# A change to a kernel

A Trainium2 kernel in raw Bass. Each change is traced through the code before it is run; then its result is given, and at the end why.

## The inputs

From the reference program:

~~~python
D_MODEL = 1024
BATCH = 1
SEQ = 256
DEPTH = 2
CHUNK = 64
N_BRANCH = 3
POOL_GROUPS = 4
POOL_GW = 128
POOL_W = POOL_GROUPS * POOL_GW
POOL_WINDOWS = (2, 4, 8, 16)
ML_HEADS = 4
ML_DH = 128
ML_W = ML_HEADS * ML_DH
CONV_W = 4
FOX_HEADS = 8
FOX_DH = 64
FOX_W = FOX_HEADS * FOX_DH
Q_BLOCK = 128
D_FF = 2816
N_EXPERTS = 8
TOP_K = 2
D_FF_EXPERT = 3584
MOE_BLOCK = 128
NORM_EPS = 1e-6
IN_SIZES = (POOL_W, ML_W, ML_W, ML_W, ML_W, ML_HEADS, ML_HEADS, FOX_W, FOX_W, FOX_W, FOX_HEADS, N_BRANCH * D_MODEL)
IN_W = sum(IN_SIZES)
N_DENSE = (DEPTH + 1) // 2
N_MOE = DEPTH // 2
DEPTH_2 = 1
HEAD_DIM = 64
RWKV_HEADS = 6
RWKV_W = RWKV_HEADS * HEAD_DIM
D_DECAY_LORA = 64
D_AAA_LORA = 64
D_GATE_LORA = 128
RWKV_SPLITS = (RWKV_W, RWKV_W, RWKV_W, D_DECAY_LORA, D_AAA_LORA, D_GATE_LORA)
RWKV_COLS = sum(RWKV_SPLITS)
GN_EPS = 64e-5
NSA_Q_HEADS = 6
NSA_KV_GROUPS = 2
NSA_Q_PER_KV = NSA_Q_HEADS // NSA_KV_GROUPS
NSA_W = NSA_Q_HEADS * HEAD_DIM
NSA_N_BRANCH = 3
CMP_LEN = 32
def setup_inputs(seed=0):
    out = dict(first_inputs(seed))
    for name, value in second_inputs(seed + 1).items():
        if name != "x":
            out[name + "_2"] = value
    return out
def setup_inputs(seed=0):
    import zlib
    import numpy as np
    out = dict(_drawn_inputs(seed))
    spreads = {}
    factors = {'ml_b_i': 64.0,
     'post_mix_norm_2': 3.577,
     'pre_ffn_norm_2': 3.566,
     'post_ffn_norm_2': 18.462,
     'rw_k_k_2': 27.071,
     'rw_k_a_2': 4.239,
     'rw_gn_w_2': 4.492,
     'rw_gn_b_2': 5.612,
     'cmp_pe_k_2': 64.0,
     'cmp_pe_v_2': 8.0,
     's5_lam_re_2': 64.0,
     's5_lam_im_2': 26.096,
     's5_log_dt_2': 27.136,
     's5_b_re_2': 37.088,
     's5_b_im_2': 36.808,
     's5_c_re_2': 35.6,
     's5_c_im_2': 36.2,
     'conv_b_2': 3.63,
     'ple_norm_2': 35.787}
    for name, (base, spread) in spreads.items():
        noise = np.random.default_rng([zlib.crc32(name.encode()), seed]).standard_normal(out[name].shape)
        drawn = base * np.exp(spread * noise) if base else spread * noise
        out[name] = __import__('jax').numpy.asarray(drawn.astype(out[name].dtype))
    for name, factor in factors.items():
        out[name] = (out[name] * factor).astype(out[name].dtype)
    return out
~~~

## The kernel

This version passes the check below. Parts that the changes do not touch are left out, as marked.

~~~python
from contextlib import ExitStack
import numpy as np
import concourse.bass as bass
from concourse import mybir
F32 = mybir.dt.float32
I32 = mybir.dt.int32
ALU = mybir.AluOpType
ACT = mybir.ActivationFunctionType
AX = mybir.AxisListType
P = 128
T = 256
TT = T // P
D = 1024
# ... lines 14 to 21 left out
FOX_HEADS, FOX_DH = 8, 64
# ... lines 23 to 25 left out
N_EXPERTS, D_FFE = 8, 3584
RW_HEADS, HD, RW_W = 6, 64, 384
# ... lines 28 to 38 left out
        self.sem, self.n = sem, 0
    def on(self, ins, by=1):
        ins.then_inc(self.sem, by)
        self.n += by
        return ins
# ... lines 44 to 46 left out
    def step(self, ins, signal=None):
# ... lines 48 to 52 left out
class Machine:
# ... lines 54 to 57 left out
        sem = lambda name: ctx.enter_context(nc.semaphore(name))
# ... lines 59 to 75 left out
        self.bank = [ctx.enter_context(nc.psum_tensor(f"bank{i}", [P, 512], F32)) for i in range(8)]
# ... lines 77 to 131 left out
    def mm(self, pe, out, lhsT, rhs, start, stop, signal=None, **kw):
        ins = pe.matmul(out, lhsT, rhs, start=start, stop=stop, **kw)
        if signal is not None:
            signal.on(ins)
        elif self.owed:
            ins.then_inc(self.slabs_used, self.owed)
            self.used += self.owed
            self.owed = 0
        return ins
    def settle(self, pe, signal):
        pe.wait_ge(signal.sem, signal.n)
        if self.owed:
            pe.sem_inc(self.slabs_used, self.owed)
            self.used += self.owed
            self.owed = 0
# ... lines 147 to 230 left out
    m.xT = m.sb("xT", [P, KD, T])
# ... lines 232 to 375 left out
def par(m, name, at=0, j=0, n=1):
    t, r = m.at[(name, at)]
    return m.param[:, t, r + j:r + j + n]
def rmsnorm(m, src, dst, name, l=0, tmp=None, add_to=None, tiles=KD, width=D, extra=None):
    nc = m.nc
    with ExitStack() as ctx:
# ... lines 382 to 384 left out
        with nc.Block() as block:
            @block.scalar
            def _(act):
                act.activation(sq[:], src, ACT.Square).then_inc(sq_ready.sem, 1)
                act.wait_ge(sum_ready.sem, 1)
                act.activation(rstd[:], m.bank[7][:, 0:T // 4], ACT.Sqrt, scale=1.0 / width, bias=m.eps[:, 0:1]).then_inc(root_ready.sem, 1)
# ... lines 391 to 466 left out
def first_projections(m, l, jobs, put, small_loads):
    nc = m.nc
    pairs = [(key, q, last) for key in jobs for q, last in ((0, False), (2, True))]
    with ExitStack() as ctx:
# ... lines 471 to 474 left out
        with nc.Block() as block:
# ... lines 476 to 498 left out
            def _(act):
                for h in range(0 if l else 2):
                    act.activation(m.hT[:, 4 * h:4 * h + 4, :], m.xT[:, 4 * h:4 * h + 4, :], ACT.Square).then_inc(sq_ready.sem, 1)
                act.wait_ge(sum_ready.sem, 1)
                act.activation(rstd[:], m.bank[7][:, 0:T // 4], ACT.Sqrt, scale=1.0 / D, bias=m.eps[:, 0:1]).then_inc(root_ready.sem, 1)
# ... lines 504 to 506 left out
            def _(v):
                k_ = Engine(v, vchain.sem)
                for k in range(0 if l else KD):
                    v.tensor_scalar(xg[:, k, :], m.xT[:, k, :], par(m, "mix_norm_g", l, k), None, ALU.mult).then_inc(xg_ready.sem, 1)
# ... lines 511 to 574 left out
        bank = m.bank[6 + i % 2]
# ... lines 576 to 603 left out
        bank = self.m.bank[6 + i % 2]
# ... lines 605 to 665 left out
def local_mixers(m, l, u, cs, dT, wgrp, wsm, y_pool, raw, qk, mv, mo, fq, gi, gf, ff):
    nc = m.nc
    with ExitStack() as ctx:
# ... lines 669 to 675 left out
        with nc.Block() as block:
# ... lines 677 to 709 left out
            def _(act):
# ... lines 711 to 717 left out
                act.activation(ex[0:4, 0, :], ab[0:4, 0, :], ACT.Exp, scale=-1.0).then_inc(exp_ready.sem, 1)
                act.activation(ex[0:8, 1, :], ab[0:8, 1, :], ACT.Exp, scale=-1.0).then_inc(exp_ready.sem, 1)
# ... lines 720 to 728 left out
                for i in range(2):
                    act.wait_ge(pair_ready.sem, i + 3)
                    act.activation(fq[:, 2 * i:2 * i + 2, :], m.bank[(7, 0)[i]][:].rearrange("p (c n) -> p c n", c=2), ACT.Copy,
                                   scale=FOX_DH ** -0.5)
            @block.vector
            def _(v):
# ... lines 735 to 784 left out
                for g in range(4):
                    v.tensor_scalar(y_pool[:, g, :], half(5 + g // 2, g % 2), par(m, "pool_scale", l, g), None, ALU.mult)
# ... lines 787 to 790 left out
def mlstm(m, l, ctx, qk, mv, mo, gi, gf, y_ml, fill):
# ... lines 792 to 805 left out
    with nc.Block() as block:
        @block.vector
        def _(v):
# ... lines 809 to 828 left out
            def norm(i):
# ... lines 830 to 832 left out
                k.step(v.scalar_tensor_tensor(out=h[:, b, :], in0=h[:, b, :], scalar=par(m, "ml_norm_g", l, i),
# ... lines 834 to 851 left out
        def _(act):
            def weights(i):
                b = i % 2
                act.wait_ge(e_ready.sem, i + 1)
                act.activation(floor[:, b, :], m.bank[0 + b][:, T:2 * T], ACT.Exp, scale=-1.0).then_inc(floor_ready.sem, 1)
# ... lines 857 to 863 left out
            for i in range(ML_HEADS):
# ... lines 865 to 869 left out
                act.activation(sq[:, b, :], h[:, b, :], ACT.Square).then_inc(sq_ready.sem, 1)
                fill.move(act)
                act.wait_ge(ms_ready.sem, i + 1)
                act.activation(rs[:, b, :], m.bank[b][:, 0:T], ACT.Sqrt, scale=1.0 / ML_DH,
# ... lines 874 to 920 left out
def attention(m, name, ctx, heads, put, fill=None, early=None):
    nc = m.nc
    n = len(heads)
    S = m.sb(f"S_{name}", [P, 2, 384], ctx=ctx)
# ... lines 925 to 928 left out
    sc_ready, vchain, s_ready, max_ready, x_ready, p_ready, pt_ready, pt_out, o_ready, o_out = m.signals(10)
# ... lines 930 to 934 left out
    with nc.Block() as block:
        @block.tensor
        def _(pe):
            def scores(i):
# ... lines 939 to 949 left out
                ins.then_inc(sc_ready.sem, 1)
# ... lines 951 to 976 left out
        def _(v):
            k = Engine(v, vchain.sem)
            def soften(i):
                b = i % 2
                v.wait_ge(sc_ready.sem, i + 1)
# ... lines 982 to 1034 left out
class Router:
# ... lines 1036 to 1043 left out
    def clear(self, g, k):
        k.step(g.memset(self.w, 0.0))
        k.step(g.memset(self.count, 0.0))
        k.step(g.memset(self.count[:, N_EXPERTS:N_EXPERTS + 1], 1.0))
# ... lines 1048 to 1067 left out
def merge(m, l, ctx, y_fox, gates, br, router):
# ... lines 1069 to 1071 left out
    added, sq_done, xg_done, sums_ready, part_out, tok_ready, root_ready, turned = m.signals(8)
    part_sums = m.sb(f"part_sums_{l}", [P, T], ctx=ctx) if router else None
    with m.nc.Block() as block:
        @block.tensor
        def _(pe):
            def sums(q):
# ... lines 1078 to 1081 left out
                for k in (2 * q, 2 * q + 1):
                    for c, w, x in ((k % 4, router.w[:, k, :], m.hT), ((k + 2) % 4, router.count, router.sq)):
                        end = k == KD - 1 and x is router.sq
                        m.mm(pe, m.bank[0][32 * c:32 * c + 32, 0:T], w, x[:, k, :], q == 0, q == 3, sums_ready if end else None,
# ... lines 1086 to 1090 left out
            for i in range(KD):
# ... lines 1092 to 1094 left out
                for k in range(4):
                    m.mm(pe, m.bank[i % 4][:, 0:T], w[:, k, i % 4 * P:(i % 4 + 1) * P], y_fox[:, k, :], k == 0, k == 3,
# ... lines 1097 to 1099 left out
            for q in range(4):
                w = m.slab(pe, (l, "out", q // 2))
                for h in range(2):
                    for k in range(KD):
# ... lines 1104 to 1106 left out
                        m.mm(pe, m.bank[4 + q][:, h * T:(h + 1) * T], w[:, k, c:c + P], merged[:, k, :], k == 0, k == KD - 1,
# ... lines 1108 to 1112 left out
            if not router:
                m.settle(pe, pair_ready)
            else:
                sums(3)
                pe.wait_ge(added.sem, 2)
# ... lines 1118 to 1120 left out
                for t in range(TT):
                    m.mm(pe, m.bank[1][:, 16 * t:16 * t + 9], part_sums[:, t * P:(t + 1) * P], router.fold[:, 0:9], True, True,
# ... lines 1123 to 1127 left out
        def _(act):
# ... lines 1129 to 1133 left out
            for q in range(4):
                act.wait_ge(added.sem, q + 1)
                act.activation(squares[:, 2 * q:2 * q + 2, :], m.xT[:, 2 * q:2 * q + 2, :], ACT.Square).then_inc(sq_done.sem, 1)
            if router:
                act.wait_ge(tok_ready.sem, 1)
                act.activation(router.r, m.bank[1][:, 0:32].rearrange("p (t n) -> p t n", t=TT)[:, :, N_EXPERTS], ACT.Sqrt,
                               scale=1.0 / D, bias=m.eps[:, 0:1]).then_inc(root_ready.sem, 1)
# ... lines 1141 to 1145 left out
        def _(v):
# ... lines 1147 to 1163 left out
            for q in range(4):
                v.wait_ge(pair_ready.sem, q + 1)
                ins = v.tensor_tensor(m.xT[:, 2 * q:2 * q + 2, :], m.xT[:, 2 * q:2 * q + 2, :],
                                      m.bank[4 + q][:].rearrange("p (c n) -> p c n", c=2), ALU.add)
                k.step(ins, added)
                for c in (2 * q, 2 * q + 1):
                    to = m.hT if router else m.kept
                    v.tensor_scalar(to[:, c, :], m.xT[:, c, :], par(m, "ffn_norm_g", l, c), None, ALU.mult)\
                        .then_inc(xg_done.sem, 1)
            if router:
# ... lines 1174 to 1177 left out
                for t in range(TT):
                    ins = v.scalar_tensor_tensor(out=router.lg[:, t, :], in0=m.bank[1][:, 16 * t:16 * t + N_EXPERTS],
# ... lines 1180 to 1182 left out
        def _(sp):
            if router:
                sp.dma_start(router.w[:, :, 0:N_EXPERTS], m.a["moe_w_router"][0].rearrange("(k p) e -> p k e", p=P))\
# ... lines 1186 to 1189 left out
def embed(m, pe, i, bank, signal=None):
    w = m.slab(pe, ("2", "ple"))
    for h in range(2):
        for k in range(PLE // P):
            m.mm(pe, m.bank[bank][:, h * T:(h + 1) * T], w[:, k, (2 * i + h) * P:(2 * i + h + 1) * P], m.ple_T[:, k, :],
                 k == 0, k == PLE // P - 1, signal if h == 1 and k == PLE // P - 1 else None)
def gated_ffn(m, name, norm, l, keys, act_tile, act_tile_v, tail, extra_bufs, post=None, extra=None):
# ... lines 1197 to 1200 left out
    with ExitStack() as ctx:
# ... lines 1202 to 1210 left out
        with nc.Block() as block:
            @block.tensor
            def _(pe):
                slab = lambda which, f: m.slab(pe, (keys[which], f // 4 * 512))
                def down(f):
                    pe.wait_ge(act_ready.sem, f + 1)
                    w = slab(2, f)
                    for c in range(KD):
                        signal = down_done if c == KD - 1 else tail_ready if f == nf - 1 and c % 2 else None
                        m.mm(pe, m.bank[4 + c // 2][:, (c % 2) * T:(c % 2 + 1) * T], w[:, f % 4, c * P:(c + 1) * P],
# ... lines 1221 to 1226 left out
                for f in range(nf):
# ... lines 1228 to 1231 left out
                    for h in range(2):
                        w = slab(h, f)
                        for k in range(KD):
                            if post and f == 0 and h == 0:
                                pe.wait_ge(xg_ready.sem, k + 1)
                            m.mm(pe, m.bank[f % 4][:, h * T:(h + 1) * T], w[:, k, (f % 4) * P:(f % 4 + 1) * P],
# ... lines 1238 to 1259 left out
                if post:
                    pe.wait_ge(p_in.sem, 1)
                    embed(m, pe, 0, 2)
                    for q in range(4):
                        pe.wait_ge(last_sq.sem, q + 1)
                        for c in (2 * q, 2 * q + 1):
                            for j in range(4):
                                m.mm(pe, m.bank[0][32 * j:32 * j + 32, 0:T // 4], m.ones[:, 0:32], xg[:, c, 64 * j:64 * j + 64],
# ... lines 1268 to 1274 left out
                m.settle(pe, down_done)
            @block.scalar
            def _(act_e):
                k = Engine(act_e, achain.sem)
                root = lambda n: act_e.activation(rstd[:], m.bank[7][:, 0:T // 4], ACT.Sqrt, scale=1.0 / D,
# ... lines 1280 to 1282 left out
                for c in range(KD if post else 0):
                    act_e.wait_ge(x_ready.sem, c // 2 + 1)
                    act_e.activation(xg[:, c, :], m.xT[:, c, :], ACT.Copy, scale=par(m, norm, l, c)).then_inc(xg_ready.sem, 1)
                    act_e.activation(m.hT[:, c, :], m.xT[:, c, :], ACT.Square).then_inc(sq_ready.sem, 1)
# ... lines 1287 to 1292 left out
                for q in range(0 if post else 4):
                    act_e.wait_ge(h_out.sem, q + 1)
                    act_e.activation(m.hT[:, 2 * q:2 * q + 2, :], m.xT[:, 2 * q:2 * q + 2, :], ACT.Square)
                if post:
# ... lines 1297 to 1299 left out
                    for q in range(4):
                        act_e.wait_ge(h_out.sem, q + 1)
                        last_sq.on(act_e.activation(xg[:, 2 * q:2 * q + 2, :], m.hT[:, 2 * q:2 * q + 2, :], ACT.Square))
                    act_e.wait_ge(last_sums.sem, 1)
                    last_root.on(act_e.activation(rstd[:], m.bank[0][:, 0:T // 4], ACT.Sqrt, scale=1.0 / D, bias=m.eps[:, 0:1]))
            @block.vector
            def _(v):
# ... lines 1307 to 1314 left out
                if post:
                    for c in range(0, KD, 2):
                        two, x = raw[:, 0, :].rearrange("p (a n) -> p a n", a=2), m.xT[:, c:c + 2, :]
# ... lines 1318 to 1336 left out
                for q in range(4):
# ... lines 1338 to 1344 left out
                    else:
                        k.step(ins, h_out)
                        for c in (2 * q, 2 * q + 1):
                            v.tensor_scalar(xg[:, c, :], m.xT[:, c, :], par(m, "mix_norm_g", 1, c), None, ALU.mult)
# ... lines 1349 to 1358 left out
def dense_ffn(m):
# ... lines 1360 to 1369 left out
    def tail(v, q, ps):
        return v.tensor_tensor(m.xT[:, 2 * q:2 * q + 2, :], m.xT[:, 2 * q:2 * q + 2, :], ps, ALU.add)
    gated_ffn(m, "ffn", "ffn_norm_g", 0, ("ffg", "ffu", "ffd"), silu, times_up, tail, [])
def conv_ffn(m):
    m.ahead = 10 ** 6
    nf = D_FF // P
    def tap(j, f):
        r = j * 2 * nf + f
        return par(m, "conv_w_2", 0, r) if r < P else par(m, "conv_w_2", P, r - P)
    def bias(f):
        return par(m, "conv_b_2", 0, f) if f < nf else par(m, "conv_b_2", nf, f - nf)
# ... lines 1381 to 1405 left out
LAST = N_EXPERTS - 1
NO_ROW = LAST * CAP
def waves(e):
    return WAVES if e < N_EXPERTS - 1 else (WAVES[0], (16, 11))
def plan_experts(m):
    a = m.a
    for e in range(N_EXPERTS):
# ... lines 1413 to 1421 left out
class Experts:
    def __init__(self, m, ctx):
# ... lines 1424 to 1447 left out
        self.spread = sb("spread", [P, 2, N_EXPERTS + 1, T])
        self.steps = sb("steps", [1, 3 * N_STEPS + 1], I32)
        self.sel = sb("sel", [P, TT, CAP])
        self.selT = sb("selT", [P, GRP, T])
# ... lines 1452 to 1455 left out
        self.ye = sb("ye", [P, GRP, T])
        self.stepf = sb("steps_f", [1, 3 * N_STEPS + 1])
        self.ids = sb("ids", [1, 2, N_EXPERTS])
        self.active, self.rank = sb("active", [1, N_EXPERTS]), sb("rank", [1, N_EXPERTS])
        self.eq = sb("eq", [1, N_EXTRA, N_EXPERTS])
        self.job = sb("job", [1, N_EXTRA])
class Prepared:
# ... lines 1463 to 1536 left out
    def vector(self, v, part):
# ... lines 1538 to 1541 left out
        if part == 0:
            v.tensor_copy(LR, par(m, "s5_lam_re_2", 0, 0, NT))
            k.step(v.tensor_copy(LI, par(m, "s5_lam_im_2", 0, 0, NT)))
# ... lines 1545 to 1591 left out
class Routes:
    def __init__(self, m, x, ctx):
# ... lines 1594 to 1598 left out
        self.diag = x.selT[:, 0:TT, 0:P]
    def start(self):
        self.vchain, self.gchain, self.consts, self.mask_ready, self.pos_ready, self.e_ready, self.top_ready, self.h_out, \
            self.first_sel, self.diag_ready, self.rb_ready, self.rb_out = self.m.signals(12)
# ... lines 1603 to 1609 stand in the diff
    w_in, some_ready, pair_ready, sig_ready, hid_ready, down_done, step_added, steps_ready = m.signals(8)
    index_ready, token_ready, pchain = m.signals(3)
    picked, brought = (Signal(x) for x in m.fetch)
    written, zero_ready, zero_in, pairs_ready, weighed = m.signals(5)
# ... lines 1614 to 1621 left out
    with nc.Block() as block:
        @block.tensor
        def _(pe):
            def locate(e):
                pe.wait_ge(token_ready.sem, 1)
                pe.wait_ge(sel_ready.sem, e)
                for t in range(TT):
                    m.mm(pe, m.bank[4][:, 0:CAP], x.token[:, t, :], x.sel[:, t, :], t == 0, t == TT - 1,
                         gath if t == TT - 1 else None)
            def gather(e):
                for g in range(GRP):
                    for t in range(TT):
                        for cg in range(4):
                            end = g == GRP - 1 and t == TT - 1 and cg == 3
                            m.mm(pe, m.bank[4 + g // 2][32 * cg:32 * cg + 32, (g % 2) * T:(g % 2 + 1) * T],
                                 x.sel[:, t, 32 * g:32 * g + 32], x.h_tok[:, t, cg * T:(cg + 1) * T], t == 0 and g % 2 == 0,
                                 t == TT - 1, gath if end else None, skip_group_check=True)
            def expand(key, e, w, banks, ready, q0=0, q1=KD // 2):
                nb = waves(e)[w][1]
                for q in range(q0, q1):
                    s = m.slab(pe, (key, e, w, q))
                    for kk in range(2):
                        k = 2 * q + kk
                        for g in range(GRP):
                            for cg in range(4):
                                end = k == KD - 1 and g == GRP - 1 and cg == 3
                                m.mm(pe, banks[g][32 * cg:32 * cg + 32, 0:32 * nb], x.he[:, e % 2, g, k, :],
                                     chunk(s[:, kk, :], cg, nb), k == 0, k == KD - 1, ready if end else None,
                                     skip_group_check=True)
                    m.done_with_slab()
            def contract(e, w):
                nb = waves(e)[w][1]
                for b in range(nb):
                    s = m.slab(pe, ("ed", e, w, b // 4))
                    for g in range(GRP):
                        for cg in range(4):
                            first, last = w == 0 and b == 0, w == 1 and b == nb - 1
                            end = last and g == GRP - 1 and cg == 3
                            m.mm(pe, DN[g // 2][32 * cg:32 * cg + 32, (g % 2) * T:(g % 2 + 1) * T], x.actT[w][:, g, b, :],
                                 s[:, b % 4, cg * T:(cg + 1) * T], first and g % 2 == 0, last, d_done if end else None,
# ... lines 1662 to 1664 left out
            def bring():
                pe.wait_ge(weighed.sem, 2)
                for t in range(TT):
                    for c in range(KD):
                        ins = pe.transpose(SC[c // 2][:, c % 2 * T + t * P:c % 2 * T + (t + 1) * P],
# ... lines 1670 to 1676 stand in the diff
                    for g in range(GRP):
# ... lines 1678 to 1684 stand in the diff
                    e = (n % 2) * 4 + j
                    m.mm(pe, DN[j // 2][:, (j % 2) * T:(j % 2 + 1) * T], m.onehot[0:8, e, :], x.rowT[:, n // 2, :], True, True,
                         sp_ready if j == 3 else None)
            pe.wait_ge(rt.consts.sem, 1)
# ... lines 1689 to 1700 left out
            for i, src in enumerate((x.pos, x.g)):
                for t in range(TT):
                    c = i * T + t * P
                    m.mm(pe, m.bank[6][0:8, c:c + P], src[:, t, :], m.ident[:], True, True,
                         rows_ready if i == 1 and t == 1 else None)
            for t in range(TT):
                m.mm(pe, m.bank[7][:, t * P:(t + 1) * P], m.ones[:], rt.diag[:, t, :], True, True, rt.rb_ready if t else None)
            for e in range(N_EXPERTS):
# ... lines 1709 to 1737 left out
                if e + 1 < N_EXPERTS:
                    locate(e + 1)
                if e == LAST:
# ... lines 1741 to 1748 stand in the diff
                    for k in range(KD):
                        ins = pe.matmul(m.bank[b][:, 0:T], w[:, k, :], m.hT[:, k, :], start=k == 0, stop=k == KD - 1)
                ins.then_inc(pair_ready.sem, 1)
                pe.wait_ge(hid_ready.sem, i + 1)
                for q in range(KD):
# ... lines 1754 to 1759 stand in the diff
                act.wait_ge(sp_ready.sem, n + 1)
                for j in range(2):
                    ins = act.activation(x.spread[:, n // 2, (n % 2) * 4 + 2 * j:(n % 2) * 4 + 2 * j + 2, :],
                                         DN[j][:].rearrange("p (e n) -> p e n", e=2), ACT.Copy)
                ins.then_inc(sp_out.sem, 1)
            for q in range(4):
                part = x.h_tok[:, q // 2, :].rearrange("p (c b r) -> p b c r", c=4, r=32)[:, q % 2 * 4:q % 2 * 4 + 4]
                act.activation(part, m.bank[2 + q][:].rearrange("p (b c r) -> p b c r", c=4, r=32), ACT.Copy,
                               scale=router.r[:, q // 2:q // 2 + 1]).then_inc(rt.h_out.sem, 1)
# ... lines 1769 to 1776 left out
            for e in range(N_EXPERTS):
                if e:
                    act.wait_ge(d_done.sem, e)
                    if e >= 2:
                        act.wait_ge(written.sem, 64 * (e - 1))
                    act.activation(x.ye[:, 0:2, :], DN[0][:].rearrange("p (g n) -> p g n", g=2), ACT.Copy).then_inc(ye_ready.sem, 1)
                    act.wait_ge(ye_ready.sem, 2 * e)
                    for cg in range(4):
                        act.dma_start(x.y_rows[(e - 1) * CAP:e * CAP, cg * T:(cg + 1) * T].rearrange("(g r) n -> r g n", r=32),
                                      x.ye[32 * cg:32 * cg + 32]).then_inc(written.sem, 16)
# ... lines 1787 to 1799 left out
            act.wait_ge(d_done.sem, N_EXPERTS)
            act.wait_ge(written.sem, 64 * LAST)
            act.activation(x.ye[:, 0:2, :], DN[0][:].rearrange("p (g n) -> p g n", g=2), ACT.Copy).then_inc(ye_ready.sem, 1)
# ... lines 1803 to 1806 left out
        def _(v):
# ... lines 1808 to 1824 left out
            def combine(e):
                v.wait_ge(d_done.sem, e + 1)
                if e:
                    v.wait_ge(written.sem, 64 * e)
                v.tensor_copy(x.ye[:, 2, :], DN[1][:, 0:T]).then_inc(ye_ready.sem, 1)
# ... lines 1830 to 1832 left out
                for g in range(GRP):
                    ins = v.scalar_tensor_tensor(out=x.selT[:, g, :], in0=x.spread[:, 0, e, :], scalar=x.slot[:, g:g + 1],
# ... lines 1835 to 1855 left out
                k.step(v.tensor_scalar(x.h_tok[:, t, :], x.h_tok[:, t, :], x.pair_g[:, t, 0:1], None, ALU.mult))
                k.step(v.scalar_tensor_tensor(out=x.h_tok[:, t, :], in0=x.second, scalar=x.pair_g[:, t, 1:2], in1=x.h_tok[:, t, :],
                                              op0=ALU.mult, op1=ALU.add), weighed)
            def add(n):
# ... lines 1860 to 1866 stand in the diff
                nf = D_FFE // P
                v.memset(x.rank[:], 1.0)
                k.step(v.tensor_scalar(x.active[:], x.count[:], float(CAP), None, ALU.is_gt))
                k.step(v.tensor_tensor_scan(x.rank[:], x.rank[:], x.active[:], 0.0, ALU.mult, ALU.add))
                jn = x.ids[:, 0, 0:N_EXTRA].rearrange("p (j a) -> p j a", a=1).broadcast_to([1, N_EXTRA, N_EXPERTS])
# ... lines 1872 to 1878 left out
                k.step(v.tensor_scalar(x.stepf[:, 3 * N_STEPS:], x.rank[:, N_EXPERTS - 1:], float(nf), 1.0, ALU.mult, ALU.add))
                v.tensor_copy(x.steps[:], x.stepf[:]).then_inc(steps_ready.sem, 1)
                v.tensor_scalar(x.spread[:, 0, N_EXPERTS, :], x.spread[:, 0, N_EXPERTS - 1, :], -1.0, float(2 * CAP - 1),
                                ALU.mult, ALU.add)
                v.tensor_copy(x.spread[:, 1, N_EXPERTS, :], x.spread[:, 1, N_EXPERTS - 1, :])
# ... lines 1884 to 1919 left out
            for e in range(N_EXPERTS):
# ... lines 1921 to 1925 left out
                for w, (b0, nb) in enumerate(waves(e)):
# ... lines 1927 to 1939 left out
                    if w == 0 and e + 1 < N_EXPERTS:
# ... lines 1941 to 1944 left out
                if e + 1 < N_EXPERTS:
                    located(e + 1)
                if e == LAST:
                    add(1)
                if e + 1 < N_EXPERTS:
                    gathered(e + 1)
# ... lines 1951 to 1957 stand in the diff
                v.scalar_tensor_tensor(out=x.some, in0=one(0), scalar=float(CAP), in1=one(1), op0=ALU.is_ge,
                                       op1=ALU.mult).then_inc(some_ready.sem, 1)
                v.wait_ge(pair_ready.sem, i + 1)
                v.wait_ge(some_ready.sem, i * 2 + 1)
                v.tensor_tensor(x.some, x.some, m.bank[5][:, 0:T], ALU.mult).then_inc(some_ready.sem, 1)
                v.wait_ge(sig_ready.sem, i + 1)
                v.wait_ge(some_ready.sem, i * 2 + 2)
                v.tensor_tensor(x.hidden, x.some, x.most, ALU.mult).then_inc(hid_ready.sem, 1)
                v.wait_ge(down_done.sem, i + 1)
                for q in range(4):
# ... lines 1968 to 1973 stand in the diff
            k.step(g.memset(rt.tri[:], 1.0))
            k.step(g.affine_select(out=rt.tri[:], in_=rt.tri[:], compare_op=ALU.is_gt, fill=0.0, base=0,
                                   pattern=[[1, P]], channel_multiplier=-1))
            k.step(g.iota(x.iota[:], pattern=[[1, CAP]], base=0, channel_multiplier=0,
# ... lines 1978 to 1982 left out
            for i in range(2):
                k.step(g.iota(x.ids[:, i, :], pattern=[[1, N_EXPERTS]], base=1 - i, channel_multiplier=0,
                              allow_small_or_imprecise_dtypes=True))
            k.step(g.memset(x.stepf[:], 0.0))
            k.step(g.memset(x.stepf[:, 0:1], float(N_EXPERTS)))
            k.step(g.memset(x.stepf[:, N_STEPS:N_STEPS + 1], float(N_EXPERTS - 1)))
# ... lines 1989 to 2002 left out
            for e in range(1, N_EXPERTS):
# ... lines 2004 to 2009 left out
            g.wait_ge(he_ready.sem, N_EXPERTS)
# ... lines 2011 to 2018 left out
        def _(sp):
# ... lines 2020 to 2027 left out
            sp.wait_ge(at_ready.sem, half * N_EXPERTS)
            sp.wait_ge(weighed.sem, 2)
            sp.wait_ge(prep.masks_done.sem, 1)
            sp.sem_inc(step_added.sem, 1)
            with sp.Fori(0, count(sp)) as i:
                e = sp.value_load(x.steps[0:1, bass.ds(i + N_STEPS, 1)], min_val=0, max_val=N_EXPERTS - 1)
                f = sp.value_load(x.steps[0:1, bass.ds(i + 2 * N_STEPS, 1)], min_val=0, max_val=D_FFE // P - 1)
                sp.wait_ge(step_added.sem, i + 1)
# ... lines 2036 to 2056 left out
class Second:
# ... lines 2058 to 2094 left out
    def project(self):
# ... lines 2096 to 2099 left out
        xg1, xg, sq1, sq2 = slot(5, 0, KD, T), self.gates[:, 0:KD, :], mixT, rw[:, 0:KD, :]
# ... lines 2101 to 2111 left out
        with ExitStack() as ctx:
# ... lines 2113 to 2123 left out
            xg_ready, xg1_ready, squared, sum_ready, root_ready, rsum_ready, spread, h_done, bc_turned, bc_out = m.signals(10)
            moved = lambda eng, key, n: eng.wait_ge(rota.out.sem, at[key] + n)
            with m.nc.Block() as block:
                @block.tensor
                def _(pe):
                    def feature(key, c, n=P, src=m.hT, each=None):
                        w, b = m.slab(pe, ("2", key)), rota.bank(pe)
                        for i in range(KD):
                            if each:
                                pe.wait_ge(each.sem, i + 1)
                            m.mm(pe, b[0:n, 0:T], w[:, i, c:c + n], src[:, i, :], i == 0, i == KD - 1,
                                 rota.ready if i == KD - 1 else None)
                    def sums(sq, b):
                        for i in range(KD):
                            for j in range(4):
                                m.mm(pe, m.bank[b][32 * j:32 * j + 32, 0:T // 4], m.ones[:, 0:32], sq[:, i, 64 * j:64 * j + 64],
                                     i == 0, i == KD - 1, sum_ready if i == KD - 1 and j == 3 else None)
                    def tokens(key, c, t, each=None):
                        w, b = m.slab(pe, ("2", key)), rota.bank(pe)
                        for i in range(KD):
                            if each:
                                pe.wait_ge(each.sem, i + 1)
                            m.mm(pe, b[:, 0:P], m.hT[:, i, t * P:(t + 1) * P], w[:, i, c:c + P], i == 0, i == KD - 1,
# ... lines 2147 to 2158 left out
                    pe.wait_ge(squared.sem, 2)
                    sums(sq1, 7)
                    pe.wait_ge(squared.sem, 4)
                    sums(sq2, 6)
# ... lines 2163 to 2243 left out
                    m.settle(pe, rota.ready)
                @block.scalar
                def _(act):
                    def copy(dst, n=P, w=T, scale=1.0):
                        b = rota.take(act)
                        rota.out.on(act.activation(dst, b[0:n, 0:w], ACT.Copy, scale=scale))
                    def raw_in(n):
                        if n >= 4:
                            act.wait_ge(shifted.sem, n - 3)
                        copy(raw[:, n % 4, 1:])
# ... lines 2254 to 2261 stand in the diff
                    root_ready.on(act.activation(r2, rsum, ACT.Sqrt, scale=1.0 / D, bias=m.eps[:, 0:1]))
                    act.wait_ge(spread.sem, 1)
                    for h in range(2):
                        root_ready.on(act.activation(rs[:, h, :], m.bank[6][:, h * T:(h + 1) * T], ACT.Copy))
# ... lines 2266 to 2269 left out
                    bc_out.on(act.activation(self.CT[2], m.bank[4][:, T:2 * T].rearrange("p (a n) -> p a n", a=2), ACT.Copy,
                                             scale=-1.0))
# ... lines 2272 to 2280 left out
                    act.activation(t1, kk, ACT.Square).then_inc(sq_ready.sem, 1)
# ... lines 2282 to 2294 left out
                    for j in range(3):
                        copy(q[:, j, :], scale=HD ** -0.5)
# ... lines 2297 to 2304 left out
                    for p in range(3):
                        b = rota.take(act)
                        rota.out.on(act.activation(sw[:, p, :], b[:, 0:T], ACT.Sigmoid, bias=par(m, "rw_w0_2", 0, p)))
                        b = rota.take(act)
                        rota.out.on(act.activation(av[:, p, :], b[:, 0:T], ACT.Sigmoid, bias=par(m, "rw_a0_2", 0, p)))
# ... lines 2310 to 2316 left out
                    act.activation(t1, t1, ACT.Exp, scale=-1.0).then_inc(exps.sem, 1)
# ... lines 2318 to 2331 left out
                def _(v):
                    s = Engine(v, vchain.sem)
                    def shift(j, key, n):
# ... lines 2335 to 2337 left out
                        s.step(v.scalar_tensor_tensor(out=rw[:, j, :], in0=rw[:, j, :], scalar=par(m, "shift_mu_2", 0, j),
                                                      in1=raw[:, b, 1:T + 1], op0=ALU.mult, op1=ALU.add), shifted)
                    for i in range(KD):
                        xg_ready.on(v.tensor_scalar(xg[:, i, :], m.xT[:, i, :], par(m, "final_norm_g", 0, i),
                                                    par(m, "pre_mix_norm_2", 0, i), ALU.mult, ALU.mult))
                    for i in range(KD):
                        xg1_ready.on(v.tensor_scalar(xg1[:, i, :], m.xT[:, i, :], par(m, "final_norm_g", 0, i), None, ALU.mult))
# ... lines 2345 to 2357 left out
                    for i in range(KD):
                        h_done.on(v.tensor_tensor(m.hT[:, i, :], xg[:, i, :], rs[:, 0, :], ALU.mult))
                        if i in (3, 5, 7):
                            j = i // 2 - 1
# ... lines 2362 to 2367 stand in the diff
                    for j in range(3):
                        shift(3 + j, "k", j)
                    for p in range(3):
                        ins = v.tensor_scalar(kk[:, p, :], k[:, p, :], par(m, "rw_k_k_2", 0, p), None, ALU.mult)
# ... lines 2372 to 2380 left out
                    for p in range(3):
                        ins = v.tensor_scalar(t2[:, p, :], av[:, p, :], -1.0, par(m, "rw_k_a_2", 0, p), ALU.add, ALU.mult)
                    s.step(ins)
                    s.step(v.scalar_tensor_tensor(out=k, in0=t2, scalar=1.0, in1=k, op0=ALU.add, op1=ALU.mult))
                    for p in range(3):
                        ins = v.tensor_scalar(bonus[:, p, :], k[:, p, :], par(m, "rw_r_k_2", 0, p), None, ALU.mult)
# ... lines 2387 to 2420 left out
                def _(g_):
# ... lines 2422 to 2444 left out
                    for x in range(2):
                        name = ("cmp_pe_k_2", "cmp_pe_v_2")[x]
                        for gr in range(2):
                            for e in range(2):
                                rows_ = slice(64 * e, 64 * e + 64)
                                src = kv[rows_, x + (0 if gr == e else 4), :].rearrange("p (n c e) -> p n c e", c=8, e=2)
                                for a8 in range(2):
                                    pe_ = par(m, name, 0, 8 * a8, 8)[rows_].rearrange("p (c a) -> p c a", a=1)\
# ... lines 2453 to 2467 left out
    def attend(self):
# ... lines 2469 to 2485 left out
        with ExitStack() as ctx:
# ... lines 2487 to 2490 left out
            mat_ready, mat_out, turned, turned_out, lm_ready, x_in, p_ready, pp_out, dx_ready, dxt_ready, x_out, xt_out, \
                sc_ready, s_ready, max_ready, e_ready, sm_ready, pt_ready, pt_out, o_ready, o_out, vchain, gchain, late_ready, late_out, late_in, angled, summed = m.signals(28)
# ... lines 2493 to 2498 left out
            with m.nc.Block() as block:
                @block.tensor
                def _(pe):
# ... lines 2502 to 2511 left out
                    def scores(i):
# ... lines 2513 to 2520 left out
                        sc_ready.on(ins)
# ... lines 2522 to 2538 left out
                    def project(key, j, out, signal=None):
                        w = m.slab(pe, ("2", key))
                        for k in range(KD):
                            m.mm(pe, out, w[:, k, j * P:(j + 1) * P], m.hT[:, k, :], k == 0, k == KD - 1,
# ... lines 2543 to 2626 left out
                    m.settle(pe, late_ready)
                @block.vector
                def _(v):
# ... lines 2630 to 2634 left out
                    def soften(i):
                        b = i % 2
                        v.wait_ge(sc_ready.sem, i + 1)
# ... lines 2638 to 2649 left out
                    def late_shift(u):
# ... lines 2651 to 2653 left out
                        k.step(v.scalar_tensor_tensor(out=x, in0=x, scalar=par(m, "shift_mu_2", 0, mu),
# ... lines 2655 to 2700 left out
                def _(act):
# ... lines 2702 to 2719 left out
                    for i, (src, dst, t) in enumerate(turns):
                        act.wait_ge(turned.sem, i + 1)
                        turned_out.on(act.activation(dst[:, t, :], m.bank[4 + i % 4][:, 0:RW_W], ACT.Copy,
                                                     scale=-1.0 if src is self.beta else 1.0))
                    powers(0)
                    powers(1)
                    for n in range(1, LEVELS + 2):
# ... lines 2727 to 2747 left out
                        if n >= LEVELS:
                            x = self.table[:, :, n - LEVELS, :]
                            act.activation(x, x, ACT.Sin, scale=2.0 * PI_INSIDE)
# ... lines 2751 to 2787 left out
    def scan(self):
# ... lines 2789 to 2794 left out
        R = flat_(self.PP).rearrange("p (t n) -> p t n", t=TT)
# ... lines 2796 to 2803 left out
        with ExitStack() as ctx:
# ... lines 2805 to 2817 left out
            with m.nc.Block() as block:
                @block.tensor
                def _(pe):
# ... lines 2821 to 2886 left out
                    def out(q, k0, k1):
                        w = m.slab(pe, ("2", "out", q // 4))
                        for k in range(k0, k1):
                            ins = m.mm(pe, m.bank[OB[q // 2]][:, q % 2 * T:(q % 2 + 1) * T], w[:, k, q % 4 * P:(q % 4 + 1) * P],
                                       mixT[:, k, :], k == 3 and q % 2 == 0, k == KD - 1, out_ready if k == KD - 1 else None,
                                       skip_group_check=True)
                    def summed_up(b):
# ... lines 2894 to 2896 left out
                        for c in (2 * b, 2 * b + 1):
                            for j in range(4):
                                m.mm(pe, m.bank[7][32 * j:32 * j + 32, 0:T // 4], m.ones[:, 0:32], osq[:, c, 64 * j:64 * j + 64],
# ... lines 2900 to 2963 left out
                    m.settle(pe, out_ready)
                    pe.wait_ge(osum_ready.sem, osum_ready.n)
                @block.vector
                def _(v):
# ... lines 2968 to 3027 left out
                    for h in range(2):
                        ins = v.scalar_tensor_tensor(out=gl[:, h, :], in0=us[:, h, :], scalar=par(m, "s5_d_2", 0, h),
# ... lines 3030 to 3033 left out
                    for b in range(4):
                        v.wait_ge(osq_ready.sem, b + 1)
                        for i in range(2):
                            ins = v.tensor_scalar(m.hT[:, 2 * b + i, :], m.bank[OB[b]][:, i * T:(i + 1) * T],
                                                  par(m, "post_mix_norm_2", 0, 2 * b + i), None, ALU.mult)
# ... lines 3039 to 3056 left out
                def _(act):
                    def sine(t):
                        sin.on(act.activation(table[:, :, t, :], table[:, :, t, :], ACT.Sin, scale=2.0 * PI_INSIDE))
# ... lines 3060 to 3078 left out
                    act.activation(sq, O, ACT.Square).then_inc(sq_ready.sem, 1)
                    act.wait_ge(var_ready.sem, 1)
                    for p in range(3):
                        ins = act.activation(sq[:, p, :], m.bank[2 + p // 2][:, (p % 2) * T:(p % 2 + 1) * T], ACT.Sqrt,
                                             scale=1.0 / HD, bias=m.eps[:, 1:2])
                    root.on(ins)
                    act.wait_ge(normed.sem, 1)
                    for p in range(3):
                        ins = act.activation(O[:, p, :], O[:, p, :], ACT.Identity, scale=par(m, "rw_gn_w_2", 0, p),
                                             bias=par(m, "rw_gn_b_2", 0, p))
# ... lines 3089 to 3096 left out
                    for b in range(4):
                        act.wait_ge(out_ready.sem, 2 * b + 2)
                        osq_ready.on(act.activation(osq[:, 2 * b:2 * b + 2, :], m.bank[OB[b]][:].rearrange("p (a n) -> p a n", a=2),
                                                    ACT.Square))
# ... lines 3101 to 3126 left out
def last_norms(m):
    nc, a = m.nc, m.a
    ORDER = (0, 2, 1, 3, 4, 6, 5, 7)
    with ExitStack() as ctx:
# ... lines 3131 to 3135 left out
        with nc.Block() as block:
            @block.tensor
            def _(pe):
                def sums(src, c, signal):
                    for k in range(KD):
                        for j in range(4):
                            m.mm(pe, m.bank[7][32 * j:32 * j + 32, c:c + T // 4], m.ones[:, 0:32], src[:, k, 64 * j:64 * j + 64],
                                 k == 0, k == KD - 1, signal if k == KD - 1 and j == 3 else None)
                def gate(n, k):
                    w = m.slab(pe, ("2", "pgate", n // 4))
                    m.mm(pe, m.bank[n // 2][:, n % 2 * T:(n % 2 + 1) * T], w[:, k, n % 4 * P:(n % 4 + 1) * P], m.xT[:, k, :],
# ... lines 3147 to 3177 left out
            def _(act):
# ... lines 3179 to 3184 left out
                act.activation(g[:], e[:], ACT.Square).then_inc(sq_ready.sem, 1)
                act.wait_ge(sum_ready.sem, 1)
                act.activation(r2[:], m.bank[7][:, T // 4:T // 2], ACT.Sqrt, scale=1.0 / D, bias=m.eps[:, 0:1]).then_inc(root_ready.sem, 1)
# ... lines 3188 to 3193 left out
            def _(v):
# ... lines 3195 to 3200 left out
                for k in range(KD):
                    k_.step(v.scalar_tensor_tensor(out=sq[:, k, :], in0=m.hT[:, k, :], scalar=par(m, "post_ffn_norm_2", 0, k),
                                                   in1=m.bank[6][:, 0:T], op0=ALU.mult, op1=ALU.mult))
                    v.tensor_tensor(m.xT[:, k, :], m.xT[:, k, :], sq[:, k, :], ALU.add).then_inc(x_ready.sem, 1)
# ... lines 3205 to 3210 left out
                for i, n in enumerate(ORDER):
                    v.wait_ge(sig_ready.sem, i + 1)
                    k_.step(v.tensor_tensor(e[:, n, :], e[:, n, :], g[:, n, :], ALU.mult))
                    v.tensor_tensor(e[:, n, :], e[:, n, :], m.xT[:, n, :], ALU.add).then_inc(out_ready.sem, 1)
# ... lines 3215 to 3268 left out
~~~

## The check

Each version is built for the chip and then run in the instruction-level simulator with its race detector on. The run must end, and the outputs must be finite and agree with the reference within bounds. A version can fail by a data race, a semaphore race, a deadlock, NaN or inf, wrong values, a read of memory that it has not written, or a refusal by the build. The simulator fills memory that was never written with NaN and refuses most reads of bytes that still belong to an earlier tile.

## Change 1, to the kernel above

~~~diff
--- before.py
+++ after.py
@@ -1603,7 +1603,7 @@
 def experts(m, x, prep, router, rt):
     nc = m.nc
     G, U, DN = m.bank[0:3], m.bank[3:6], m.bank[6:8]
-    SC = [m.bank[i] for i in range(4)]
+    SC, LAST_SC = [m.bank[i] for i in range(4)], [m.bank[i] for i in range(4, 8)]
     chunk = lambda ap, cg, nb: ap.rearrange("p (b c r) -> p c b r", c=4, r=32)[:, cg]
     gath, he_ready, g_ready, sg_ready, u_ready, mul_done, at_ready, d_done, ye_ready, sc_ready, added, sel_ready, selT_ready, \
         rows_ready, rows_out, sp_ready, sp_out, vchain = m.signals(18)
@@ -1670,7 +1670,6 @@
                                            x.h_tok[:, t, c * P:(c + 1) * P], m.ident[:])
                 sc_ready.on(ins)
             def scatter(e):
-                pe.wait_ge(added.sem, 1)
                 pe.wait_ge(ye_ready.sem, 2 * (e + 1))
                 pe.wait_ge(selT_ready.sem, 1)
                 for hf in range(2):
@@ -1678,7 +1677,7 @@
                         for cg in range(4):
                             r = slice(32 * cg, 32 * cg + 32)
                             end = hf == 1 and g == GRP - 1 and cg == 3
-                            m.mm(pe, SC[cg][:, hf * T:(hf + 1) * T], x.ye[r, g, hf * P:(hf + 1) * P], x.selT[r, g, :],
+                            m.mm(pe, LAST_SC[cg][:, hf * T:(hf + 1) * T], x.ye[r, g, hf * P:(hf + 1) * P], x.selT[r, g, :],
                                  g == 0, g == GRP - 1, sc_ready if end else None, skip_group_check=True)
             def spread(n):
                 for j in range(4):
@@ -1741,8 +1740,8 @@
                     bring()
                 pe.wait_ge(at_ready.sem, half * e + half)
                 contract(e, 1)
-            scatter(N_EXPERTS - 1)
-            m.settle(pe, sc_ready)
+            m.settle(pe, d_done)
+            pe.wait_ge(added.sem, 1)
             with pe.Fori(0, count(pe)) as i:
                 pe.wait_ge(w_in.sem, i * 48 + 48)
                 for b, w in ((4, wg), (5, wu)):
@@ -1754,6 +1753,8 @@
                     ins = pe.matmul(m.bank[q // 2][:, (q % 2) * T:(q % 2 + 1) * T], x.wd[:, q * P:(q + 1) * P], x.hidden,
                                     start=True, stop=True)
                 ins.then_inc(down_done.sem, 1)
+            scatter(N_EXPERTS - 1)
+            m.settle(pe, sc_ready)
         @block.scalar
         def _(act):
             def spread_out(n):
@@ -1860,7 +1861,7 @@
                 v.wait_ge(sc_ready.sem, n)
                 for cg in range(4):
                     ins = v.tensor_tensor(m.xT[:, 2 * cg:2 * cg + 2, :], m.xT[:, 2 * cg:2 * cg + 2, :],
-                                          SC[cg][:].rearrange("p (c n) -> p c n", c=2), ALU.add)
+                                          (SC, LAST_SC)[n - 1][cg][:].rearrange("p (c n) -> p c n", c=2), ALU.add)
                 ins.then_inc(added.sem, 1)
             def plan_steps():
                 wide = lambda ap: ap.rearrange("p (a c) -> p a c", a=1).broadcast_to([1, N_EXTRA, N_EXPERTS])
@@ -1951,7 +1952,6 @@
                 if e in (3, 5):
                     prep.vector(v, e // 2 - 1)
             combine(N_EXPERTS - 1)
-            add(2)
             with v.Fori(0, count(v)) as i:
                 c = v.value_load(x.steps[0:1, bass.ds(i, 1)], min_val=0, max_val=N_EXPERTS)
                 one = lambda part: x.spread[:, part, bass.ds(c, 1), :].rearrange("p a n -> p (a n)")
@@ -1968,6 +1968,8 @@
                     ins = v.tensor_tensor(m.xT[:, 2 * q:2 * q + 2, :], m.xT[:, 2 * q:2 * q + 2, :],
                                           m.bank[q][:].rearrange("p (c n) -> p c n", c=2), ALU.add)
                 ins.then_inc(step_added.sem, 1)
+                v.wait_ge(step_added.sem, i + 2)
+            add(2)
         @block.gpsimd
         def _(g):
             k = Engine(g, rt.gchain.sem)
@@ -2254,8 +2256,9 @@
                     for h in range(2):
                         squared.on(act.activation(sq1[:, 4 * h:4 * h + 4, :], m.xT[:, 4 * h:4 * h + 4, :], ACT.Square))
                     for h in range(2):
-                        act.wait_ge(xg1_ready.sem, 4 * h + 4)
-                        squared.on(act.activation(sq2[:, 4 * h:4 * h + 4, :], xg1[:, 4 * h:4 * h + 4, :], ACT.Square))
+                        for i in range(4 * h, 4 * h + 4):
+                            ins = act.activation(sq2[:, i, :], m.xT[:, i, :], ACT.Square, scale=par(m, "final_norm_g", 0, i))
+                        squared.on(ins)
                     act.wait_ge(sum_ready.sem, 1)
                     root_ready.on(act.activation(r1, m.bank[7][:, 0:T // 4], ACT.Sqrt, scale=1.0 / D, bias=m.eps[:, 0:1]))
                     act.wait_ge(rsum_ready.sem, 1)
@@ -2362,6 +2365,7 @@
                             v.wait_ge(rota.ready.sem, j + 1)
                             rota.out.on(v.tensor_tensor(kv[:, j, :], m.bank[j][:, 0:T], rs[:, 0, :], ALU.mult))
                     v.wait_ge(xg1_ready.sem, KD)
+                    v.wait_ge(squared.sem, 4)
                     v.wait_ge(root_ready.sem, 4)
                     for i in range(KD):
                         v.tensor_tensor(m.xT[:, i, :], xg1[:, i, :], rs[:, 1, :], ALU.mult)
~~~

### Trace

1. The hunks in order.
 - 1603: adds `LAST_SC`, banks 4 to 7.
 - 1670: removes `pe.wait_ge(added.sem, 1)` from `scatter`.
 - 1678: `scatter` writes `LAST_SC[cg]` instead of `SC[cg]`.
 - 1741: before the PE loop now stand `m.settle(pe, d_done)` and `pe.wait_ge(added.sem, 1)`.
 - 1754: `scatter` and `m.settle(pe, sc_ready)` follow the PE loop.
 - 1860: `add(2)` reads `LAST_SC`.
 - 1951 and 1968: `add(2)` moves after the vector loop, whose body gains `v.wait_ge(step_added.sem, i + 2)`.
 - 2254: `sq2` is squared from `m.xT` with scale `final_norm_g`, and the `xg1_ready` waits go.
 - 2362: vector gains `v.wait_ge(squared.sem, 4)`.

2. Banks 6 and 7 are `DN`, and the last contraction's result lies there. Could `scatter` overwrite them before they are read? ACT reads `DN[0]` and vector reads `DN[1][:, 0:T]` in `combine(7)`, each with an increment of `ye_ready`. The total is 16 after expert 7. `scatter(7)` still has `pe.wait_ge(ye_ready.sem, 2 * (e + 1))`, that is 16, so both reads are complete.

3. Banks 4 and 5 carry the step's gate and up products. In the last trip PE waits `hid_ready >= i+1`. Vector produces `hidden` after `sig_ready` and after its read of bank 5, with `some_ready` at `i*2+2` between them. The ACT line that reads bank 4 is left out, but the next trip's gate matmul already depends on that same chain. `pe.wait_ge(at_ready.sem, half * e + half)` before `contract(e, 1)` covers the up results of expert 7. The new writes have the ordering they need.

4. Banks 0 to 3: `bring` fills them and `add(1)` reads them. In trip 0 the down matmuls overwrite them. The wait on `added >= 1` left `scatter`, but it stands ahead of the whole loop. At trip 1 the down matmuls wait `hid_ready >= 2`, which vector gives after its four adds of trip 0; a middle trip repeats this. After the loop nothing printed on PE writes banks 0 to 3. The removed wait is therefore replaced.

5. Accumulation and tiling in `scatter`: the order is hf, then g, then cg, and each cg is a row tile with its own bank. The Trainium skill's PSUM page says row tiles may not share a bank at once; banks 4, 5, 6 and 7 are distinct for cg 0 to 3. The first matmul of hf 1 clears the written bits of the whole bank, but the hf 0 group has ended by then and its data stays. The preceding down matmuls go to banks 0 to 3.

6. Are the scatter's operands still intact? `x.ye` is written by ACT from `DN[0]` and by `combine(7)`, which also writes `x.selT`, before their loops, and `selT_ready >= 1` is waited for. Printed loop writes go to `x.some`, `x.hidden` and `m.xT`, with `x.most` read. Formerly `add(2)` held vector until the scatter was done, so sharing storage between `x.some` and `x.ye` would have been safe before and would not be now. The definitions of `some`, `most` and `hidden` are in lines left out. The printed allocations give `ye` and `selT` their own `sb` tensors, and the one printed view into `selT` is `rt.diag`, used early. The first trip's weight DMAs on SP never waited for the scatter, in either version. Nothing printed shows a clash; this remains a residual risk.

7. Signal counts in the PE tail: `d_done` is 8 when emitted, one per expert, so the first `settle` waits 8 and releases `owed`. `scatter`'s `m.mm` then finds `owed` 0 and adds nothing to `slabs_used`. The release formerly rode on the first scatter matmul, with the same amount. `sc_ready` is 1 from `bring` and 2 from `scatter`; the last `settle` waits 2.

8. Can the engines wait in a circle? Vector runs `add(1)` at `sc_ready` 1, then `combine(7)` at `d_done` 8, then the loop. PE needs `added` 1, which precedes `combine(7)`. PE leaves the loop after down of the last trip, then scatters on `ye_ready` 16, which ACT and vector give before their loops. Vector's `add(2)` then gets `sc_ready` 2. No printed line waits for `added` 2 before the loop, so no cycle is visible.

9. `step_added`: SP adds 1, then each vector trip adds 1. After trip 0 it is 2 and vector waits 2; after trip i it is i+2. Could SP's own increment be unordered with vector's? Trip 0's vector increment follows `down_done`, which follows `w_in` 48, whose DMAs SP issues after `sp.sem_inc`. The next increment needs the next trip's weights, issued after SP's wait i+1. Each value has one way to arise.

10. `m.xT` through the adds: trip 0's add waits `down_done` 1, issued by PE after `added >= 1`, so `add(1)` has completed. The new wait of i+2 completes trip i's add before either trip i+1 or `add(2)`. `add(2)` waits `sc_ready` 2, issued after PE saw `added` 1. The sum has the same terms in a different order, a rounding difference only.

11. In `project`, ACT computes Square(scale * x) with a [P, 1] scale, as `gated_ffn` does with `ACT.Copy` and `par`. The Trainium skill's ScalarE page gives out = func(scale * in + bias), so the value is (x*g)^2, equal to the square of `xg1`. `par(m, "final_norm_g", 0, i)` is already read by vector at the opening of this block with no wait.

12. Does `squared` still mean the same? Two increments for `sq1`, then one per four squares of `sq2`, on i = 3 and i = 7: total 4. ACT is strict FIFO by the skill's PSUM page, and the increment sits on the last square of each half. PE's waits at 2 and 4 fit.

13. ACT now reads `m.xT` later than before, and vector overwrites it with `xg1 * rs`. The added `v.wait_ge(squared.sem, 4)` stands before that write. `sq2` lies in `rw`, which vector writes in `shift` with raw data later; dropping the `xg1_ready` wait lets ACT write `rw` sooner, but the printed early vector instructions write `xg` and `xg1`, not `rw`. `xg1` is still waited for by `v.wait_ge(xg1_ready.sem, KD)`.

14. Weighing: no printed line leaves a write or read open. The riskiest new access is the scatter's write of banks 4 to 7 after the loop, closed by `ye_ready >= 16` and `hid_ready >= i + 1`. The remaining doubt is the hidden storage of `x.some`, `x.most` and `x.hidden` against `x.ye` and `x.selT`, which would give a data race if shared. The forecast is that the version will pass.

Verdict before the run: it passes the check (chance of passing: 83 in 100).

### Result

The version passed the check. It also gave the right result on a Trainium2 chip.

## Why change 1 passed

A near version failed with a data race:

~~~text
RaceCondition: Single-core race (core 0)
READ(xT) without proper synchronization with prior op WRITE(xT) which is DVE instruction #802, but this READ is only synchronized with DVE instructions through #801.
Prior Instruction I-12077 : DVE TensorTensor wait:S[phase0_23]>=R[DVE_tmp_12062] out=[dt.float32@xT_set:[[2048, 128], [1, 512]]] in=[dt.float32@xT_set:[[2048, 128], [1, 512]], dt.float32@bank0_set:[[512, 128], [1, 512]]] op=AluOpType.add 
Current Instruction I-12084 : DVE TensorTensor wait:S[phase0_9]>=2 out=[dt.float32@xT_set:[[2048, 128], [1, 512]]] in=[dt.float32@xT_set:[[2048, 128], [1, 512]], dt.float32@bank4_set:[[512, 128], [1, 512]]] op=AluOpType.add 
~~~

From that version to this one:

~~~diff
--- before.py
+++ after.py
@@ -1969,4 +1969,5 @@
                                           m.bank[q][:].rearrange("p (c n) -> p c n", c=2), ALU.add)
                 ins.then_inc(step_added.sem, 1)
+                v.wait_ge(step_added.sem, i + 2)
             add(2)
         @block.gpsimd
~~~

The easiest break is the order of two vector adds on `m.xT`. `add(2)` used to stand before the vector loop and now follows it, so it reads the `xT` that the last trip wrote.

In the near version, I-12077 is the loop's add from bank 0 and I-12084 is the first add of `add(2)`, from bank 4. The latter waits only for a semaphore at 2. From the code this is likely `v.wait_ge(sc_ready.sem, n)`, which says PE has scattered and nothing about the last trip's adds. The message says the read is synchronized through DVE #801 while the write is #802.

The only differing line is `v.wait_ge(step_added.sem, i + 2)`. SP adds 1 and each trip adds 1, so the value after trip i is i + 2, and the wait passes only when that trip's adds are complete. The deciding rule, that vector program order alone does not order a read after a write, comes from the message. The VectorE page also denies that the DRAIN makes this safe, though it says one intervening DVE op removes the staleness, and three adds lie between this pair. The near version on a chip: not run.

In the kernel before the change, `add(2)` preceded the loop. Between trips, SP's `sp.wait_ge(step_added.sem, i + 1)` likely carried the order through weights, PE and `down_done`.

The trace in hindsight. The forecast was right. Step 10 decided it: the wait of i + 2 completes trip i's add before `add(2)`, exactly what the near version lacked. Step 9's count of i + 2 recounts correctly, as do 16 for `ye_ready`, 8 for `d_done` and 4 for `squared`. Step 6 left open whether `x.some`, `x.most` or `x.hidden` share bytes with `x.ye` or `x.selT`; the pass shows that the checker met no such race. Steps 3, 9 and 13 rested partly on left-out lines: the ACT read of bank 4, the SP loop's DMAs, and the other early vector writes. The weighing named the scatter's bank writes as riskiest, while the near run points at the `xT` adds that step 10 had closed.

To carry over. When a read-modify-write of a buffer moves behind a loop that updates the same buffer on the same Vector engine, check for a semaphore wait that the last trip's own increment must meet, or an explicit drain; a wait on the PE result does not cover it where PE has not waited for that increment, either itself or through another engine that waited for it.
